# A change to a kernel

A Trainium2 kernel in Tile. Each change is traced through the code before it is run; then its result is given, and at the end why.

## The inputs

From the reference program:

~~~python
D_MODEL = 1024
BATCH = 1
SEQ = 1024
DEPTH = 1
NSA_HEADS = 8
NSA_KV_GROUPS = 2
NSA_HPG = NSA_HEADS // NSA_KV_GROUPS
NSA_HEAD_DIM = 64
N_NSA_BRANCH = 3
CMP_LEN = 32
CMP_STRIDE = 16
CMP_HIDDEN = 128
SLC_LEN = 64
SLC_TOPK = 16
WINDOW = 512
Q_BLOCK = 128
FORCE_SCORE = 1.0e4
GLA_HEADS = 4
GLA_DK = 64
GLA_DV = 128
GLA_GATE_RANK = 16
GLA_GATE_TAU = 16.0
GLA_CHUNK = 64
ROPE_THETA = 500000.0
ROPE_DIM = NSA_HEAD_DIM // 4
D_FF = (8 * D_MODEL + 3 * 256 - 1) // (3 * 256) * 256
EPS = 1e-6
NEG_INF = -1e30
NSA_Q_COLS = NSA_HEADS * NSA_HEAD_DIM
NSA_KV_COLS = N_NSA_BRANCH * 2 * NSA_KV_GROUPS * NSA_HEAD_DIM
NSA_GATE_COLS = NSA_HEADS * N_NSA_BRANCH
GLA_QK_COLS = GLA_HEADS * GLA_DK
GLA_V_COLS = GLA_HEADS * GLA_DV
MERGE_COLS = 2 * D_MODEL
IN_COLS = NSA_Q_COLS + NSA_KV_COLS + NSA_GATE_COLS + 2 * GLA_QK_COLS + 2 * GLA_V_COLS + GLA_GATE_RANK + MERGE_COLS
kernel_name = 'hybrid_nsa_gla_gated_merge_block'
_drawn_inputs = setup_inputs
def setup_inputs(seed: int = 0) -> dict:
    key = jax.random.key(seed)
    ks = jax.random.split(key, 20)
    L = DEPTH
    def nrm(k, shape, scale):
        return jax.random.normal(k, shape, jnp.float32) * scale
    flat_blk = CMP_LEN * NSA_HEAD_DIM
    return {
        'x': nrm(ks[0], (BATCH, SEQ, D_MODEL), 1.0),
        'norm_mix': 1.0 + nrm(ks[1], (L, D_MODEL), 0.02),
        'w_in': nrm(ks[2], (L, D_MODEL, IN_COLS), D_MODEL ** -0.5),
        'cmp_pe_k': nrm(ks[3], (L, CMP_LEN, NSA_HEAD_DIM), 0.1),
        'cmp_pe_v': nrm(ks[4], (L, CMP_LEN, NSA_HEAD_DIM), 0.1),
        'cmp_k_w1': nrm(ks[5], (L, flat_blk, CMP_HIDDEN), flat_blk ** -0.5),
        'cmp_k_w2': nrm(ks[6], (L, CMP_HIDDEN, NSA_HEAD_DIM), CMP_HIDDEN ** -0.5),
        'cmp_v_w1': nrm(ks[7], (L, flat_blk, CMP_HIDDEN), flat_blk ** -0.5),
        'cmp_v_w2': nrm(ks[8], (L, CMP_HIDDEN, NSA_HEAD_DIM), CMP_HIDDEN ** -0.5),
        'gla_gate_w2': nrm(ks[9], (L, GLA_GATE_RANK, GLA_QK_COLS), GLA_GATE_RANK ** -0.5),
        'gla_gate_b': nrm(ks[10], (L, GLA_QK_COLS), 0.1),
        'gla_norm': 1.0 + nrm(ks[11], (L, GLA_DV), 0.02),
        'w_up_nsa': nrm(ks[12], (L, NSA_Q_COLS, D_MODEL), NSA_Q_COLS ** -0.5),
        'w_up_gla': nrm(ks[13], (L, GLA_V_COLS, D_MODEL), GLA_V_COLS ** -0.5),
        'w_out': nrm(ks[14], (L, D_MODEL, D_MODEL), D_MODEL ** -0.5),
        'norm_ffn': 1.0 + nrm(ks[15], (L, D_MODEL), 0.02),
        'w_ffn_gate': nrm(ks[16], (L, D_MODEL, D_FF), D_MODEL ** -0.5),
        'w_ffn_up': nrm(ks[17], (L, D_MODEL, D_FF), D_MODEL ** -0.5),
        'w_ffn_down': nrm(ks[18], (L, D_FF, D_MODEL), D_FF ** -0.5),
        'norm_final': 1.0 + nrm(ks[19], (D_MODEL,), 0.02),
    }
def setup_inputs(seed=0):
    import zlib
    import numpy as np
    out = dict(_drawn_inputs(seed))
    spreads = {}
    factors = {'norm_mix': 3.578,
     'cmp_pe_k': 8.0,
     'cmp_pe_v': 20.92,
     'gla_gate_b': 3.536,
     'gla_norm': 7.603,
     'norm_ffn': 11.771,
     'norm_final': 8.021}
    for name, (base, spread) in spreads.items():
        noise = np.random.default_rng([zlib.crc32(name.encode()), seed]).standard_normal(out[name].shape)
        drawn = base * np.exp(spread * noise) if base else spread * noise
        out[name] = jnp.asarray(drawn.astype(out[name].dtype))
    for name, factor in factors.items():
        out[name] = (out[name] * factor).astype(out[name].dtype)
    return out
~~~

## The kernel

This version passes the check below. Parts that the changes do not touch are left out, as marked.

~~~python
from collections import deque
from contextlib import ExitStack
import numpy as np
import concourse.bass as bass
import concourse.tile as tile
from concourse import mybir
from concourse._compat import with_exitstack
F32 = mybir.dt.float32
F32R = mybir.dt.float32r
BF = mybir.dt.bfloat16
U8 = mybir.dt.uint8
AF = mybir.ActivationFunctionType
OP = mybir.AluOpType
AX = mybir.AxisListType.X
T, D, DFF = 1024, 1024, 2816
NK, NB, NF, NM = D // 128, T // 128, DFF // 128, D // 128
# ... lines 17 to 24 left out
NP, MH = NF // 2, NM // 2
# ... lines 26 to 58 left out
class Fill:
    def __init__(self):
        self.q, self.credit = deque(), 0.0
    def add(self, items):
        self.q.extend(items)
    def run(self, ns):
        self.credit += ns
        while self.q and self.credit > 0:
            cost, fn = self.q.popleft()
            self.credit -= cost
            fn()
        if not self.q:
            self.credit = 0.0
    def cost(self):
        return sum(c for c, _ in self.q)
    def flush(self):
        while self.q:
            self.q.popleft()[1]()
        self.credit = 0.0
PAIR, PMAX, PREP = 4, 3, 3
LAT, WAIT, LOADED = 155.0, 300.0, 1500.0
NBIG, NMID, NSMALL = 16, 10, 8
NU, FINE = 4, 3
class Plan:
    def __init__(self, brs, fill, unit):
        self.fill, self.unit = fill, unit
        self.t, self.free = 0.0, dict(A=0.0, D=0.0, P=0.0)
# ... lines 86 to 88 left out
        self.turns, self.pend = deque(), deque()
        self.scores = deque()
        self.prep = deque()
        self.known = {}
        seen = None
        for b in brs:
# ... lines 95 to 97 left out
            for fn, n in b.scores():
                self.scores.append((b, fn, n))
            b.ready = None
            ts = b.turns()
            for k, (fn, n) in enumerate(ts):
                self.turns.append((b, fn, n, k == len(ts) - 1))
        n = len(self.scores)
        self.prep = deque((g, i, n - k) for g, i, k in self.prep)
    def on(self, eng, ready, dur):
        self.free[eng] = max(self.free[eng], ready + LAT) + dur
        return self.free[eng]
    def prepare(self):
        u = self.prep.popleft()[:2]
        self.unit(*u)
        t = self.on("D", self.t, 404.0)
        t = self.on("P", t, 2061.0)
        t = self.on("D", t, 808.0)
        self.known[u] = self.on("P", t, 2748.0)
    def score_at(self):
        if not self.scores:
            return None
        b, fn, n = self.scores[0]
        u = (b.g, b.i)
        if self.prep and len(self.scores) <= self.prep[0][2] + PREP:
            self.prepare()
        held = 0 if b.br == 0 else 1
# ... lines 124 to 126 left out
    def score(self):
        b, fn, n = self.scores.popleft()
        fn()
# ... lines 130 to 135 left out
        self.s.pop(0)
        pf = self.p.pop(0) if b.br else 0.0
# ... lines 138 to 153 left out
    def turn(self):
        b, fn, n, last = self.turns.popleft()
        later = fn()
        self.t += 218.0 * n
        self.tb.pop(0)
# ... lines 159 to 165 left out
    def value_at(self):
        if not self.pend:
            return None
        t, _, _, b, _ = self.pend[0]
        return max(t, self.o) if b.br == 0 and b.j == 0 else t
    def value(self):
        _, later, n, b, last = self.pend.popleft()
# ... lines 173 to 178 left out
    def run(self):
        ops = dict(T=(self.turn_at, self.turn), S=(self.score_at, self.score), P=(self.value_at, self.value))
        while self.scores or self.turns or self.pend:
# ... lines 182 to 187 left out
            if self.fill.q and self.d <= self.t and nxt[0] > self.t + WAIT:
                cost, fn = self.fill.q.popleft()
                self.t += cost
                said = fn()
                if said == "pause":
                    self.d = self.on("A", self.t, 478.0) + LAT
                elif said in ("part", "load"):
                    self.d = self.t + (LOADED if said == "load" else LOADED / 2)
                    self.on("A", self.t + 2500.0, 1040.0)
                continue
            self.t = nxt[0] if not self.fill.q or nxt[0] <= self.t + WAIT else min(nxt[0], self.d)
@with_exitstack
def layer_kernel(ctx, tc, a, outT):
    nc = tc.nc
    V, S, P, PE, SP = nc.vector, nc.scalar, nc.gpsimd, nc.tensor, nc.sync
    cst = ctx.enter_context(tc.tile_pool(name="cst", bufs=1))
    edge = ctx.enter_context(tc.tile_pool(name="edge", bufs=1, side="right"))
    edge.tile([128, 120], F32, name="edge")
    dr = ctx.enter_context(tc.tile_pool(name="dr", bufs=1, space=bass.MemoryType.DRAM))
    wpool = tc.alloc_tile_pool(name="wp", bufs=1)
    mcst = tc.alloc_tile_pool(name="mcst", bufs=1)
    sb = tc.alloc_tile_pool(name="sb", bufs=1)
    rows = tc.alloc_tile_pool(name="rows", bufs=1, side="right")
    cur = dict(pool=sb, tag="b", bufs=NMID)
    banks = {}
    def psum(nm, **tags):
        if "open" in banks:
            banks["open"].close()
        banks["open"] = ExitStack()
        banks["pool"] = banks["open"].enter_context(
            tc.tile_pool(name=nm, bufs=1, space=bass.MemoryType.PSUM, reuse_waits="tile"))
# ... lines 219 to 221 left out
    ctx.callback(lambda: banks["open"].close())
    ctx.enter_context(tc.manual_schedule(engines={mybir.EngineType.PE}))
# ... lines 224 to 227 left out
    def ps_o():
        return bank("o")
# ... lines 230 to 234 left out
    def big(nm, dt=F32, shape=(1024,)):
        return sb.tile([128, *shape], dt, name=nm, tag="c", bufs=NBIG)
    def prob(nm, dt=F32, shape=(1024,)):
        return sb.tile([128, *shape], dt, name=nm, tag="p", bufs=4)
    def row(nm, dt=F32, shape=(1024,)):
        return rows.tile([128, *shape], dt, name=nm, tag="h", bufs=2 * NK)
    def mid(nm, dt=F32, shape=(512,)):
        return cur["pool"].tile([128, *shape], dt, name=nm, tag=cur["tag"], bufs=cur["bufs"])
    def small(nm, dt=F32, shape=(256,)):
        return sb.tile([128, *shape], dt, name=nm, tag="e", bufs=NSMALL)
    def tiny(nm, n, bufs=2):
        return sb.tile([128, n], F32, name=nm, bufs=bufs)
    def f(ap):
        return ap.bitcast(F32)
    def hs(hf):
        return slice(512 * hf, 512 * (hf + 1))
# ... lines 251 to 266 left out
    def load_consts():
        load(ident, a["consts"][:, CI:CI + 128])
        load(tri, a["consts"][:, CTRI:CTRI + 128])
        load(cmul, a["consts"][:, CMUL:CMUL + 64])
        load(ggain, a["gla_norm"])
        load(w2b, a["gla_w2b"])
        V.tensor_copy(identb, ident)
        t = big("cst1")
        load(t[:, :768], a["consts"][:, CMD:CMD + 768])
# ... lines 276 to 279 left out
        load(t[:, :64 * NLV], a["consts"][:, CLEV:CLEV + 64 * NLV])
        V.tensor_copy(lev.rearrange("p b n -> p (b n)"), t[:, :64 * NLV])
    def part(src, wh, wl, eng=None, wf=None):
# ... lines 283 to 285 left out
        S.activation(wh, wf, AF.Copy)
        (eng or V).tensor_tensor(wl, wf, f(wh), OP.subtract)
    def half_weights(src, o):
        n = min(4, src.shape[1] - o)
        wh = wpool.tile([128, 4, 128], F32R, name="wh", bufs=3)
        wl = wpool.tile([128, 4, 128], F32R, name="wl", bufs=3)
        part(*[t.rearrange("p a b -> p (a b)") for t in (src[:, o:o + n, :], wh[:, :n, :], wl[:, :n, :])], eng=P)
        return wh, wl
    def three(ps, wh, wl, xh, xl, first, last):
        PE.matmul(ps, wh, xh, start=first, stop=False)
        PE.matmul(ps, wh, xl, start=False, stop=False)
        PE.matmul(ps, wl, xh, start=False, stop=last)
    def dense(jobs, two=True, per=1, ready=None):
        w, out = dict(ready or {}), []
        def load(n, o):
            if n < len(jobs) and o < jobs[n][0].shape[1] and (n, o) not in w:
                w[n, o] = half_weights(jobs[n][0], o)
        def at(n):
            def getw(k):
                wh, wl = w[n, k // 4 * 4]
                return wh[:, k % 4, :], wl[:, k % 4, :]
            return getw
        out += [(0.0, lambda: load(0, 0)), (0.0, lambda: load(0, 4))]
        for n in range(len(jobs)):
            items = jobs[n][1](at(n))
            cut = (len(items) // 2 if two else 0) + 4 * per
            out.append((0.0, lambda n=n: load(n + 1, 0)))
            out += items[:cut]
            out.append((0.0, lambda n=n: load(n + 1, 4)))
            out += items[cut:]
        return out
    def products(getw, bank, xh, xl, w0, evac, fine=False):
        st, out, n = {}, [], len(xh)
        def at(k, i):
            if k + i == 0:
                st["p"] = bank()
            wh, wl = getw(w0 + k)
            w, x = ((wh, xh[k]), (wh, xl[k]), (wl, xh[k]))[i]
# ... lines 324 to 338 left out
    def rms_root(st, n, denom, r, tmp=None):
        v, q = [t[:, :n] for t in tmp or (tiny("nv", 32), tiny("nq", 32))]
        S.activation(q, st[:, :n], AF.Ln, scale=1.0 / denom, bias=eps)
        V.tensor_scalar(v, st[:, :n], -0.5 / denom, -0.5 * EPS, op0=OP.mult, op1=OP.add)
        S.activation(q, q, AF.Exp, scale=-0.5)
        V.tensor_mul(v, v, q)
        V.tensor_mul(v, v, q)
        V.scalar_tensor_tensor(r, v, 1.5, q, op0=OP.add, op1=OP.mult)
    def diagonals(r):
        n, part, out = r.shape[1], r, []
        for i in range(2):
            q = sb.tile([128, 4], F32R, name="rq", bufs=4)[:, :n]
            V.tensor_copy(q, part)
            dg = mid("dg", F32R, (4, 128))[:, :n, :]
# ... lines 353 to 362 left out
    def log_exp():
        tc.keep_in_program_order(S.preload_act_table_set("natural_log_exp_and_others"))
    def log_sigmoid(out, z):
        S.activation(out, z, AF.Abs)
        S.activation(out, out, AF.Exp, scale=-1.0)
        S.activation(out, out, AF.Ln, bias=1.0)
        V.scalar_tensor_tensor(out, z, 0.0, out, op0=OP.min, op1=OP.subtract)
# ... lines 370 to 372 left out
    log_exp()
    warm = prob("warm", BF)[:, :512]
    V.memset(warm, 0.0)
    wp = ps_d()
# ... lines 377 to 379 left out
    rbc = cst.tile([128, 1024], F32, name="rbc")
    rtok = mcst.tile([128, NB], F32, name="rtok")
    ssq = big("ssq")
    def load(dst, src):
        tc.keep_in_program_order(SP.dma_start(dst, src))
    for k in range(NK):
# ... lines 386 to 389 left out
        wh, wl = wh2[:, k % 2, :384], wl2[:, k % 2, :384]
        with tc.high_priority():
            load(xf[:, hs(0)], a["xT"][:, k, hs(0)])
            if k == 0:
                load(gains, a["gains"])
            load(wf, a["w_s"][:, k, :])
            load(xf[:, hs(1)], a["xT"][:, k, hs(1)])
            for hf in range(2):
                x, hi = xf[:, hs(hf)], th[:, hs(hf)]
                S.activation(hi, x, AF.Copy, scale=gains[:, 0, k:k + 1])
                if hf == 0:
                    S.activation(wh, wf, AF.Copy)
                V.scalar_tensor_tensor(tl[:, hs(hf)], x, gains[:, 0, k:k + 1], f(hi), op0=OP.mult, op1=OP.subtract)
                if hf == 0:
                    (P if k > 1 else V).tensor_tensor(wl, wf, f(wh), OP.subtract)
        w0.append((wh, wl))
        if k == 0:
            S.activation(ssq, xf, AF.Square)
        else:
            S.activation(xf, xf, AF.Square)
            if k < NK - 1:
                P.tensor_add(ssq, ssq, xf)
# ... lines 412 to 418 left out
    def scaled(dst, ps, hf, s=None):
        if s is None:
            V.tensor_mul(dst, ps, rbc[:, hs(hf)])
        else:
            V.scalar_tensor_tensor(dst, ps, s, rbc[:, hs(hf)], op0=OP.mult, op1=OP.mult)
    V.tensor_add(ssq, ssq, xf)
    ssh, ssl = big("ssh", F32R), big("ssl", F32R)
    for hf in range(2):
        S.activation(ssh[:, hs(hf)], ssq[:, hs(hf)], AF.Copy)
        V.tensor_tensor(ssl[:, hs(hf)], ssq[:, hs(hf)], f(ssh[:, hs(hf)]), OP.subtract)
    acc = [ps_m(), ps_m(), ps_t(), ps_t(), ps_t(), ps_t()]
    dst = [x[hf][:, i, :] for x, i in ((qg, 0), (qg, 1), (kg, 0)) for hf in range(2)]
    for k in range(NK):
        wh, wl = w0[k]
        for hf in range(2):
            for m in range(3):
                three(acc[2 * m + hf], wh[:, bs(m)], wl[:, bs(m)], hhf[hf][k], hlf[hf][k], k == 0, k == NK - 1)
    for n in range(2):
        S.activation(dst[n], acc[n], AF.Copy)
    def first_roots():
        for h, sp in enumerate((ps_o(), ps_d())):
            PE.matmul(sp, onesr, ssh[:, hs(h)], start=True, stop=False)
            PE.matmul(sp, onesr, ssl[:, hs(h)], start=False, stop=True)
            rms_root(sp, 512, float(D), rbc[:, hs(h)], [mid("nv"), mid("nq")])
        for n in (2, 3, 4, 5, 0, 1):
            scaled(dst[n], acc[n] if n > 1 else dst[n], n % 2, 0.125 if n < 4 else None)
    def root_turned():
        ps = ps_o()
        for b in range(NB):
            PE.matmul(ps[:, b:b + 1], rbc[0:1, bs(b)], ones[0:1, 0:1], start=True, stop=True)
        V.tensor_copy(rtok, ps[:, :NB])
    def proj(evac, bank=ps_m, fine=False):
        def make(getw):
            out = []
            for hf in range(2):
                out += products(getw, bank, hhf[hf], hlf[hf], 0,
                                lambda p, hf=hf: evac(p, hf), fine)
            return out
# ... lines 457 to 463 stand in the diff
        for k in range(NK):
            if k % per == 0:
                wh, wl = big("th", F32R), big("tl", F32R)
            o = (k % per) * ncol
            part(src[:, k, :], wh[:, o:o + ncol], wl[:, o:o + ncol], wf=mid("wt") if ncol > NA else None)
            parts.append((wh[:, o:o + ncol], wl[:, o:o + ncol]))
        for b in range(NB):
            ps = ps_t()[:, :ncol]
            for k, (wh, wl) in enumerate(parts):
                PE.matmul(ps, hh[k][:, bs(b)], wh, start=k == 0, stop=False)
                PE.matmul(ps, hh[k][:, bs(b)], wl, start=False, stop=False)
                PE.matmul(ps, hl[k][:, bs(b)], wh, start=False, stop=k == NK - 1)
            evac(ps, b, rtok[:, b:b + 1])
            for fn in after.get(b, []):
                fn()
    vs = [big(f"vs{i}", F32R, (2, 4, 128)) for i in range(4)]
    gz = mcst.tile([128, NB, 24], F32, name="gz")
    lr = mcst.tile([128, NB, 16], F32, name="lr")
    def evac_a(ps, b, rt):
        V.tensor_scalar(gz[:, b, :], ps[:, 256:280], rt, None, op0=OP.mult)
        V.tensor_scalar(lr[:, b, :], ps[:, 280:296], rt, None, op0=OP.mult)
        hi, lo = vs[b // 2][:, b % 2, :, :64], vs[b // 2][:, b % 2, :, 64:]
        src = ps[:, :256].rearrange("p (a d) -> p a d", a=4)
        S.activation(hi, src, AF.Copy, scale=rt)
        V.scalar_tensor_tensor(lo, src, rt, f(hi), op0=OP.mult, op1=OP.subtract)
    vgd = dr.tile([NB, 128, 512], F32, name="vgd")
    def evac_b(ps, b, rt):
        t = mid("vt")
        S.activation(t, ps, AF.Copy, scale=rt)
        SP.dma_start(vgd[b], t)
    token_proj(a["w_b"], 512, 2, evac_b)
    lsg = [None] * 4
    lrT = [small("lrT") for _ in range(4)]
    for t in lrT:
        P.memset(t[0:32, :], 1.0)
    def turn_rank(p):
        ps = ps_t()
# ... lines 501 to 503 left out
    def decay(p):
        z = mid("z")
        lsg[p] = mid("lsg", shape=(2, 256))
        ps = ps_d()
        for b in range(2):
            PE.matmul(ps[:, 256 * b:256 * (b + 1)], lrT[p][0:17, bs(b)], w2b, start=True, stop=True)
        S.activation(z, ps, AF.Copy)
        log_sigmoid(lsg[p].rearrange("p a b -> p (a b)"), z)
    st = [[mcst.tile([128, 256], F32, name=f"st{i}{j}") for j in range(2)] for i in range(2)]
    for i in range(2):
        for j in range(2):
            P.memset(st[i][j], 0.0)
# ... lines 516 to 518 left out
    XQ = [[prob("xq", shape=(4, 2, 2, 64)) for _ in range(2)] for _ in range(2)]
    for i in range(2):
        for g in range(2):
            P.memset(XQ[i][g], 0.0)
    def gla_prep(c):
# ... lines 524 to 527 left out
        ps = ps_o()
        for j in range(2):
            PE.matmul(ps[:, bs(j)], lsg[c // 2][:, c % 2, bs(j)], tri, start=True, stop=True)
        S.activation(cum.rearrange("p a b -> p (a b)"), ps[:, :256], AF.Copy)
        d["v"] = mid("vc")
# ... lines 533 to 537 left out
        for g, n in ((0, 4), (1, NLV - 4)):
            for i in range(4 * g, 4 * g + n):
                h = LEVELS[i]
                v = lv(cum, h)
                P.tensor_tensor(lv(xx[g][:, i - 4 * g], h), v,
                                v[:, :, :, h - 1:h].to_broadcast([128, 2, 64 // h, 2 * h]), OP.subtract)
            S.activation(xx[g][:, :n], xx[g][:, :n], AF.Abs)
            S.activation(xx[g][:, :n], xx[g][:, :n], AF.Exp, scale=-1.0)
            for i in range(4 * g, 4 * g + n):
# ... lines 547 to 552 left out
                P.tensor_tensor(x[:, :, :, :h], x[:, :, :, :h], lv(d["k"], h)[:, :, :, :h], OP.mult)
# ... lines 554 to 563 left out
        d["at"] = mid("at", shape=(2, 2, 128))
# ... lines 565 to 573 left out
            V.tensor_mul(d["at"][:, :, o, :], ps[:, :256].rearrange("p (j t) -> p j t", j=2),
                         ident[:, None, :].to_broadcast([128, 2, 128]))
# ... lines 576 to 578 left out
        ps = ps_t()
# ... lines 580 to 586 left out
    def gla_out(c):
# ... lines 588 to 594 left out
        ot = mid("ot", shape=(GH, 128))
        S.activation(ot.rearrange("p h t -> p (h t)"), po, AF.Copy)
        SP.dma_start(obd[:, :, bs(c)], ot)
        del CH[c]
    def gla_turn(c):
        d = CH[c]
        ps = ps_o()
# ... lines 602 to 604 left out
        S.activation(kt.rearrange("p a b -> p (a b)"), ps[:, :256], AF.Copy)
    def gla_state(c):
        d = CH[c]
        ps = ps_o()
# ... lines 609 to 611 left out
        for j in range(2):
            for o in range(2):
                r = slice(64 * o, 64 * o + 64)
                V.scalar_tensor_tensor(st[(c + 1) % 2][j][r, bs(o)], st[c % 2][j][r, bs(o)], d["ls"][r, j:j + 1],
                                       ps[r, 256 * j + 128 * o:256 * j + 128 * (o + 1)], op0=OP.mult, op1=OP.add)
    after = {2: [lambda: turn_rank(0)], 3: [lambda: decay(0)], 4: [lambda: turn_rank(1)],
             5: [lambda: decay(1), lambda: gla_prep(0)]}
    token_proj(a["w_a"], NA, 3, evac_a, after)
    gate = gz
    S.activation(gate, gz, AF.Exp, scale=-1.0)
    V.tensor_scalar(gate, gate, 1.0, None, op0=OP.add)
# ... lines 623 to 652 left out
    P.memset(kc, 0.0)
    vc = [[mcst.tile([128, 128], F32R, name=f"vc{g}{o}") for o in range(2)] for g in range(NG)]
    def compress_job(kv):
        d = {}
        def evac(p, hf):
            if hf == 0:
                d["s"] = [big("kst") for _ in range(NG)]
                d["w1"] = [big("w1", shape=(8, 128)) for _ in range(2)]
# ... lines 661 to 665 left out
            for g in range(NG):
                r = slice(64 * g, 64 * g + 64)
                t, bc = d["s"][g], rbc[r, hs(hf)]
                V.tensor_mul(t[0:64, hs(hf)], p[r, :], bc)
                if hf == 0:
                    V.tensor_mul(t[64:128, 0:511], p[r, 1:512], rbc[r, 1:512])
                else:
                    V.tensor_mul(t[64:128, 511:1023], p[r, :], bc)
            if hf == 0:
                b = d["b"] = mid("pb")[:, :128]
                V.tensor_scalar(b, d["w1"][0][:, 0, :], d["pe"][:, 0:1], None, op0=OP.mult)
                for j in range(1, 16):
                    V.scalar_tensor_tensor(b, d["w1"][j // 8][:, j % 8, :], d["pe"][:, j:j + 1], b,
                                           op0=OP.mult, op1=OP.add)
        def hidden(g):
            def fn():
# ... lines 682 to 695 left out
            return fn
        def turned():
# ... lines 698 to 701 left out
            P.memset(hd, 0.0)
            S.activation(hd[:, :128].rearrange("p (g n) -> p g n", g=NG)[:, :, 0:63],
                         ps[:, :128].rearrange("p (g n) -> p g n", g=NG)[:, :, 0:63], AF.Copy)
        def second():
# ... lines 706 to 715 left out
            for g in range(NG):
                src = ps[0:64, 64 * g:64 * (g + 1)]
                for o, v in enumerate(vc[g]):
                    r = slice(64 * o, 64 * o + 64)
                    V.tensor_scalar(v, ident, 0.0, None, op0=OP.mult)
                    S.activation(v[r, 0:64], src, AF.Copy)
                    V.tensor_tensor(v[r, 64:128], src, f(v[r, 0:64]), OP.subtract)
# ... lines 723 to 727 left out
    def key_job(br):
        def evac(p, hf):
            if hf == 0:
                ks[br] = [big(f"ks{br}{g}", F32R) for g in range(NG)]
            rc, rs = mid("rc"), mid("rs")
            SP.dma_start(rc, a["rope"][:, 0, hs(hf)])
            SP.dma_start(rs, a["rope"][:, 1, hs(hf)])
            kt, sw = mid("krt"), mid("ksw")
# ... lines 736 to 740 left out
            for g in range(NG):
                r, o = slice(64 * g, 64 * g + 64), slice(64 - 64 * g, 128 - 64 * g)
                k = ks[br][g]
                S.activation(k[r, hs(hf)], kt[r, :], AF.Copy)
                V.tensor_tensor(k[o, hs(hf)], kt[r, :], f(k[r, hs(hf)]), OP.subtract)
        return a["w_t"][6 + br], proj(evac)
    zd = dr.tile([20, 128, T], F32, name="zd")
    def gate_job(j, bank=ps_m, fine=False):
        def evac(p, hf):
            t = mid("zt")
            if j < 4:
                e = mid("ze")
                V.tensor_mul(t, p, rbc[:, hs(hf)])
                log_sigmoid(e, t)
                S.activation(e, e, AF.Exp)
                P.tensor_tensor(t, t, e, OP.mult)
            else:
                S.activation(t, p, AF.Copy)
                P.tensor_tensor(t, t, rbc[:, hs(hf)], OP.mult)
# ... lines 760 to 763 left out
    w1, w2 = dense([j1]), dense([key_job(0)])
    fill.add(dense([j0]) + w1[:7] + h0 + w1[7:16] + t0 + w1[16:] + s0 + w2[:7] + h1 + w2[7:16] + t1 + w2[16:] + s1
             + dense([key_job(1)] + [gate_job(j) for j in range(4)]))
    ratio = fill.cost() / (8 * (860 + 7 * 430 + 3220) + 1500)
    for cost in gla_stream():
        fill.run(cost * ratio)
    fill.flush()
# ... lines 771 to 773 left out
    fill.add(dense([query_job(g, j) for g in range(NG) for j in range(2)]))
    def squares(h, hf):
        tz, sq = prob("tz", shape=(2, 512)), mid("sq")
        SP.dma_start(tz[:, 0, :], obd[:, h, hs(hf)])
        SP.dma_start(tz[:, 1, :], zd[h, :, hs(hf)])
        qh, ql = mid("qh", F32R), mid("ql", F32R)
        S.activation(sq, tz[:, 0, :], AF.Square)
        S.activation(qh, sq, AF.Copy)
        P.tensor_tensor(ql, sq, f(qh), OP.subtract)
        return tz, qh, ql
    pieces = [(h, hf) for h in range(GH) for hf in range(2)]
    ahead = [squares(*pieces[0])]
    for n, (h, hf) in enumerate(pieces):
        if n + 1 < len(pieces):
            ahead.append(squares(*pieces[n + 1]))
        fill.run(4400)
        tz, *parts = ahead.pop(0)
        ps = ps_t()
        for i, t in enumerate(parts):
            PE.matmul(ps, onesr, t, start=i == 0, stop=i == 1)
        nv, nq = mid("nv"), mid("nq")
        rms_root(ps, 512, float(GDV), nq, [nv, nq])
        t = tz[:, 0, :]
        V.scalar_tensor_tensor(t, t, ggain, nq, op0=OP.mult, op1=OP.mult)
        V.tensor_mul(t, t, tz[:, 1, :])
        SP.dma_start(ob2[:, h, hs(hf)], t)
    fill.flush()
    psum("pp2", s=2, t=2, o=1, d=1)
    oa = [[None, None], [None, None]]
    spare = deque([ps_d])
# ... lines 804 to 806 left out
    fill.add(dense([gate_job(4 + j, ps_fill, True) for j in range(16)], per=FINE))
    UN = {}
    def unit(g, i):
# ... lines 810 to 816 left out
        P.tensor_mul(qa, qt, rp[:, 0:1, :].to_broadcast([128, 2, 128]))
        P.tensor_mul(qb, qb, rp[:, 1:2, :].to_broadcast([128, 2, 128]))
        P.tensor_add(qa, qa, qb)
        both = big("qs", F32R, (2, 2, 2, 128))
        qs = d["qs"] = [both[:, 0], both[:, 1]]
        for par in range(2):
# ... lines 823 to 825 left out
            P.tensor_tensor(qs[par][r, 1], qa[r], f(qs[par][r, 0]), OP.subtract)
            P.tensor_tensor(qs[par][o, 1], qa[r], f(qs[par][r, 0]), OP.subtract)
        d["gt"] = gate[:, i, 12 * g:12 * g + 12].rearrange("p (h b) -> p b h", b=3)
    class Branch:
# ... lines 830 to 875 left out
        def weigh(self, pars, ps, z):
# ... lines 877 to 880 left out
            for i, par in enumerate(pars):
                p = self.p[par] = ps[i]
                if par:
                    S.activation(p, p, AF.Copy, scale=r[:, i:i + 1])
# ... lines 885 to 913 left out
        def turned(self, pt, c):
            th, tl = mid("pth", F32R), mid("ptl", F32R)
            S.activation(th[:, :c], pt[:, :c], AF.Copy)
            V.tensor_tensor(tl[:, :c], pt[:, :c], f(th[:, :c]), OP.subtract)
            return th, tl
        def cmp_turn(self):
# ... lines 920 to 923 left out
            def later():
                d["o"] = ps_o()
# ... lines 926 to 948 left out
        def finish(self):
# ... lines 950 to 954 left out
            fo = mid("fo")
            S.activation(fo[0:64, :], po[64:128, :], AF.Copy)
# ... lines 957 to 963 left out
    ud = dr.tile([NM, 128, T], F32, name="ud")
    obh, obl = [], []
    def up_job(m):
        def make(getw):
            def evac(p, hf):
                t = mid("zt")
                S.activation(t, p, AF.Copy)
# ... lines 971 to 977 left out
    early = {}
    def load_ob(n):
        hf = n // 2
        for h in (2 * (n % 2), 2 * (n % 2) + 1):
# ... lines 982 to 986 left out
            S.activation(th, t, AF.Copy)
            (V if h % 2 else P).tensor_tensor(tl, t, f(th), OP.subtract)
        if n < 3:
            return "part"
        ups = dense([up_job(m) for m in range(NM - NU, NM)], per=FINE)
        n = len(ups) - 8 * FINE
        fill.add(ups[:n] + [(0.0, lambda: early.update({(0, o): half_weights(a["w_up"][0], o) for o in (0, 4)}))] + ups[n:])
        return "load"
    fill.add([(0.0, lambda n=n: load_ob(n)) for n in range(4)])
    Plan(brs, fill, unit).run()
    spare.extend([ps_t, ps_o])
    oah, oal = [], []
    for g in range(NG):
        for j in range(2):
            th, tl = big("oah", F32R), big("oal", F32R)
            for hf in range(2):
                S.activation(th[:, hs(hf)], oa[g][hf][:, j, :], AF.Copy)
                V.tensor_tensor(tl[:, hs(hf)], oa[g][hf][:, j, :], f(th[:, hs(hf)]), OP.subtract)
            oah.append(th)
            oal.append(tl)
    fill.flush()
    psum("pp3", m=7, o=1)
    mg = [[None] * NK for _ in range(2)]
    def merge_job(m):
        def make(getw):
            out, ps = [], {}
            for hf in range(2):
                def keep_ps(p, hf=hf):
                    ps[hf] = p
                def evac(p, hf=hf):
                    za, zb = mid("za"), mid("zb")
                    SP.dma_start(za, zd[4 + m, :, hs(hf)])
                    SP.dma_start(zb, zd[12 + m, :, hs(hf)])
                    if m >= NM - NU:
                        u = mid("u")
                        SP.dma_start(u, ud[m, :, hs(hf)])
                    S.activation(za, za, AF.Sigmoid)
                    S.activation(zb, zb, AF.Sigmoid)
                    if m >= NM - NU:
                        P.tensor_tensor(zb, u, zb, OP.mult)
                    else:
                        V.tensor_mul(zb, ps[hf], zb)
                    V.tensor_mul(za, za, p)
                    V.tensor_add(za, za, zb)
                    t = mg[hf][m] = row("mg", F32R, (2, 512))
                    S.activation(t[:, 0, :], za, AF.Copy)
                    V.tensor_tensor(t[:, 1, :], za, f(t[:, 0, :]), OP.subtract)
                if m < NM - NU:
                    out += products(getw, ps_m, [t[:, hs(hf)] for t in obh], [t[:, hs(hf)] for t in obl], 4, keep_ps)
                out += products(getw, ps_m, [t[:, hs(hf)] for t in oah], [t[:, hs(hf)] for t in oal], 0, evac)
            return out
        return a["w_up"][m][:, 0:4 if m >= NM - NU else 8, :], make
    fill.add(dense([merge_job(m) for m in range(NM)], ready=early))
    fill.flush()
# ... lines 1041 to 1047 stand in the diff
    def out_job(hf, m):
        def make(getw):
            def evac(p):
                xv = XN[hf, m] = mid("xn")
                sq = mid("sacc")
                SP.dma_start(xv, a["xT"][:, m, hs(hf)])
                V.tensor_add(xv, p, xv)
                S.activation(sq, xv, AF.Square)
                S.dma_start(x1d[hf][m], xv)
                if m == 0:
                    sacc[hf] = sq
                else:
                    V.tensor_add(sacc[hf], sacc[hf], sq)
            return products(getw, ps_m, [t[:, 0, :] for t in mg[hf]],
                            [t[:, 1, :] for t in mg[hf]], 0, evac)
        return a["w_out"][m], make
    def split(src, th, tl, eng):
        S.activation(th, src, AF.Copy)
        eng.tensor_tensor(tl, src, f(th), OP.subtract)
    def total(st, sq, r, tmp=None):
        for i, t in enumerate(sq):
            PE.matmul(st, ones, t, start=i == 0, stop=i == len(sq) - 1)
        rms_root(st, 512, float(D), r, tmp or [mid("nv"), mid("nq")])
    XB = {}
    def normed(hf, m):
        t = XN[hf, m]
        V.scalar_tensor_tensor(t, t, gains[:, 1, m:m + 1], rbc[:, hs(hf)], op0=OP.mult, op1=OP.mult)
        return t
    def first_blocks():
        for m in range(NM):
            t = normed(0, m)
            b = XB["11" if m < MH else "21", m % MH] = fa.tile([128, 2, 512], F32R, name="xb", tag="xb", bufs=8)
            split(t, b[:, 0, :], b[:, 1, :], V)
    log_exp()
    fill.add(dense([out_job(0, m) for m in range(NM)], False))
    fill.flush()
    work = dense([out_job(1, m) for m in range(NM)], False)
    fill.add(work[:11] + [(900.0, lambda: total(ps_o(), [sacc[0]], rbc[:, hs(0)])), (0.0, first_blocks)] + work[11:])
    fill.flush()
# ... lines 1087 to 1093 stand in the diff
    def t2_block(j):
        b11, b12, b22 = XN[0, j], XN[1, j], XN[1, MH + j]
        V.tensor_sub(b11, b12, b11)
        t2 = XN["T2", j] = mid("t2")
        V.tensor_sub(t2, b22, b11)
        block("T2", j, t2, V)
    def t1_block(j):
        block("T1", j, XN[0, j], V)
        V.tensor_sub(XN[1, j], XN[1, MH + j], XN[1, j])
    def t3_block(j):
        block("T3", j, XN[1, j], V)
        V.tensor_sub(XN[0, MH + j], XN[0, MH + j], XN["T2", j])
    def t4_block(j):
        block("T4", j, XN[0, MH + j], V)
    MAKE = [(second_block, j + MH * n) for j in range(MH) for n in range(2)]
    MAKE += [(fn, j) for fn in (t2_block, t1_block, t3_block, t4_block) for j in range(MH)]
# ... lines 1110 to 1116 stand in the diff
                for o in range(2):
                    t = self.raw[f"{i + 1}{o + 1}"] = fa.tile([128, 512], F32, name="wr", tag="wr", bufs=8)
                    SP.dma_start(t, self.src[2 * self.p + i][:, 4 * o:4 * o + 4, :].rearrange("p a b -> p (a b)"))
        def sums(self, nm):
            r = self.raw
            if nm not in r:
                x, y = dict(S1=("21", "22"), S2=("S1", "11"), S3=("11", "21"), S4=("12", "S2"))[nm]
                x, y = self.sums(x), self.sums(y)
# ... lines 1125 to 1138 stand in the diff
                xh, xl = XB[x, k][:, 0, :], XB[x, k][:, 1, :]
                ps, c = self.ps[bank], slice(128 * k, 128 * k + 128)
                PE.matmul(ps, wh[:, c], xh, start=first and k == 0, stop=False, skip_group_check=not first)
                PE.matmul(ps, wh[:, c], xl, start=False, stop=False, skip_group_check=not first)
                PE.matmul(ps, wl[:, c], xh, start=False, stop=k == MH - 1, skip_group_check=not first)
        def copy(self, nm, bank):
            t = self.s[nm] = mid("sc")
            S.activation(t, self.ps[bank], AF.Copy)
        def after(self, what):
            s, ps = self.s, self.ps
            if what.startswith("="):
                self.done(self.p, what[1:], None, ps.pop(what[1:]))
            elif what.startswith("copy"):
                self.copy(what[4], what[5])
            if what == "11":
                V.tensor_add(s["1"], ps.pop("B"), s["1"])
                self.done(self.p, "11", s.pop("1"), None)
            elif what == "copy3A":
                P.tensor_tensor(s["3"], s["3"], s.pop("5"), OP.add)
                self.done(self.p, "22", s.pop("3"), None)
            elif what == "12":
                V.tensor_add(s["2"], ps.pop("C"), s["2"])
                self.done(self.p, "12", s.pop("2"), None)
            elif what == "21":
                self.done(self.p, "21", None, ps.pop("A"))
    SEVEN = (("11", "11", "A", True, "copy1A"), ("12", "21", "B", True, "11"), ("S2", "T2", "A", False, "copy2A"),
             ("S1", "T1", "C", True, "copy5C"), ("S3", "T3", "A", False, "copy3A"), ("S4", "22", "C", False, "12"),
             ("22", "T4", "A", False, "21"))
    EIGHT = (("11", "11", "11", True, ""), ("12", "21", "11", False, "=11"), ("21", "11", "21", True, ""),
             ("22", "21", "21", False, "=21"), ("11", "12", "12", True, ""), ("21", "12", "22", True, ""),
             ("12", "22", "12", False, "=12"), ("22", "22", "22", False, "=22"))
    actd = [[dr.tile([128, 512], F32, name="actd") for _ in range(7)] for _ in range(NP)]
    G, U = {}, {}
    def gated(p, blk, t, ps):
        if t is None:
            t = mid("g")
        S.activation(t, t if ps is None else ps, AF.Silu)
        G[p, blk] = t
    def raised(p, blk, t, ps):
        g = G.pop((p, blk))
        if t is None:
            t = g
        V.tensor_mul(t, g, t if ps is None else ps)
        U[blk] = t
        d, dma = actd[p], (S if p == NP - 1 else SP).dma_start
        if blk in ("11", "21", "22"):
            dma(d[dict([("11", 0), ("21", 1), ("22", 5)])[blk]], t)
        if "11" in U and "12" in U:
            t1 = U["T1"] = mid("t1")
            V.tensor_sub(t1, U["12"], U.pop("11"))
            dma(d[3], t1)
        if "22" in U and "T1" in U and "T2" not in U:
            t2 = U["T2"] = mid("t2")
            V.tensor_sub(t2, U["22"], U["T1"])
            dma(d[2], t2)
        if "22" in U and "12" in U:
            t3 = U.pop("12")
            P.tensor_tensor(t3, U.pop("22"), t3, OP.subtract)
            dma(d[4], t3)
        if "21" in U and "T2" in U:
            t4 = mid("t4")
            P.tensor_tensor(t4, U.pop("21"), U["T2"], OP.subtract)
            dma(d[6], t4)
            U.clear()
    pairs = []
    for p in range(NP):
        pairs += [Pair(a["w_gate"], p, gated), Pair(a["w_upf"], p, raised)]
    todo = [(q, s) for n in (0, 4) for q in pairs[:2] for s in EIGHT[n:n + 4]] + [(q, s) for q in pairs[2:] for s in SEVEN]
# ... lines 1207 to 1227 stand in the diff
    fb = tc.alloc_tile_pool(name="fb", bufs=1, side="right", reuse_waits="tile")
    x1, wd, split_w = {}, {}, {}
    sums = [[], []]
    H = [slice(0, 256), slice(256, 512)]
    def plus(blk, mp, ps, c=slice(0, 512)):
        xv = x1[blk, mp][:, c]
        V.tensor_add(xv, xv, ps[:, c])
    def square(blk, mp, n, add=True, c=slice(0, 512)):
        sq = mid("sq")
        S.activation(sq[:, c], x1[blk, mp][:, c], AF.Square)
        if add and sums[n]:
            V.tensor_add(sums[n][0], sums[n][0], sq)
        else:
            sums[n].append(sq)
    def store(blk, mp, hf, c=slice(0, 512)):
        m = mp + (MH if blk[0] == "2" else 0)
        xv, at = x1[blk, mp][:, c], slice(512 * hf + c.start, 512 * hf + c.stop)
        V.scalar_tensor_tensor(xv, xv, gains[:, 2, m:m + 1], rbc[:, at], op0=OP.mult, op1=OP.mult)
        SP.dma_start(outT[:, m, at], xv)
    room = fb.tile([128, 512], F32, name="wd", tag="wd21", bufs=NP)
    def load_wd(nm, p):
        if (nm, p) not in wd:
            t = wd[nm, p] = room if (nm, p) == ("21", 0) else fb.tile([128, 512], F32, name="wd", tag="wd" + nm, bufs=NP)
            SP.dma_start(t, a["w_down"][p][int(nm[1]) - 1][int(nm[0]) - 1])
        return wd[nm, p]
    def load_x1(blk, mp):
        t = x1[blk, mp] = mid("x1")
        m, hf = mp + (MH if blk[0] == "2" else 0), int(blk[1]) - 1
        SP.dma_start(t, x1d[hf][m])
    def weight(n, p):
        if n == 0 and p < 3:
            t = fa.tile([128, 512], F32, name="wr", tag="wr", bufs=8)
# ... lines 1260 to 1262 left out
        if n in (1, 4):
            w12 = fa.tile([128, 512], F32, name="wr", tag="wr", bufs=8)
# ... lines 1265 to 1271 left out
        if n == 4:
            s3 = wd.pop(("21", p))
# ... lines 1274 to 1279 left out
    def both_halves(p, eng):
        wh, wl = split_w[p] = [fb.tile([128, 512], F32R, name="wd", tag="wd" + nm, bufs=NP) for nm in ("21", "11")]
        split(weight(6, p), wh, wl, eng)
    def operands(n, p, h=None):
        c = slice(0, 512) if h is None else H[h]
        ar = fa.tile([128, 512], F32, name="ar", tag="wr", bufs=8)
        SP.dma_start(ar[:, c], actd[p][n][:, c])
        x = fa.tile([128, 2, 512], F32R, name="xb", tag="xb", bufs=8)
        if h is None:
            wh = wpool.tile([128, 512], F32R, name="wh", bufs=3)
            wl = wpool.tile([128, 512], F32R, name="wl", bufs=3)
            split(weight(n, p), wh, wl, P)
        else:
            if p not in split_w:
                both_halves(p, P)
            wh, wl = split_w[p]
        split(ar[:, c], x[:, 0, c], x[:, 1, c], V)
        return wh, wl, x[:, 0, c], x[:, 1, c]
    def roots(n, c=slice(0, 512)):
# ... lines 1299 to 1302 left out
        rms_root(st, w, float(D), rbc[:, 512 * n + c.start:512 * n + c.stop],
                 [fa.tile([128, 512], F32, name="nv", tag="ws", bufs=4) for _ in range(2)])
    ALL = 4
    BANK = "ABABABA"
    OUT = ("11", "11", "12", "22", "22", "12", "21")
    todo = [(n, p) for n in range(7) for p in range(NP if n < 6 else ALL)]
    todo += [(6, p, h) for h in range(2) for p in range(ALL, NP)]
    ready, ps = deque(), {}
    at = {}
    def when(i, fn, *args):
        at.setdefault(i, []).append(lambda: fn(*args))
    def finish_second(i):
        for mp in range(MH):
# ... lines 1316 to 1318 left out
        for k in range(2 * MH):
            when(i + 3 + k, store, "21"[k // MH] + "2", k % MH, 1)
    def finish_half(i, h):
        for mp in range(MH):
# ... lines 1323 to 1326 left out
        for k in range(2 * MH):
            when(i + 5 + k // 2, store, "12"[k // MH] + "1", k % MH, 0, H[h])
    with tc.manual_schedule(engines={mybir.EngineType.SP}):
        for i in range(3):
            ready.append(operands(*todo[i]))
        q.after(s[4])
        psum("pp4", m=8)
        log_exp()
        for i, (n, p, *h) in enumerate(todo):
            if p == 0:
                if n in (0, 1, 3):
                    ps[BANK[n]] = [ps_m() for _ in range(MH)]
                if n in (0, 1, 2, 6):
                    for mp in range(MH):
                        when(i + mp + (0 if n == 6 else 3), load_x1, ("11", "12", "22", 0, 0, 0, "21")[n], mp)
            if i + 3 < len(todo):
                ready.append(operands(*todo[i + 3]))
            if n == 6 and p < ALL and not h:
                both_halves(p + ALL, V)
            wh, wl, xh, xl = ready.popleft()
            for fn in at.pop(i, ()):
                fn()
# ... lines 1349 to 1353 left out
            for mp in range(MH):
# ... lines 1355 to 1357 left out
                PE.matmul(dst, wh[:, c], xh, start=first and p == 0, stop=False, skip_group_check=not first)
                PE.matmul(dst, wh[:, c], xl, start=False, stop=False, skip_group_check=not first)
                PE.matmul(dst, wl[:, c], xh, start=False, stop=p == NP - 1, skip_group_check=not first)
            if p == NP - 1 and n < 5:
                for mp in range(MH):
# ... lines 1363 to 1369 left out
        for i in sorted(at):
            for fn in at[i]:
                fn()
    fa.release()
    fb.release()
    wpool.release()
# ... lines 1376 to 1420 left out
~~~

## The check

Each version is built for the chip and then run in the instruction-level simulator with its race detector on. The run must end, and the outputs must be finite and agree with the reference within bounds. A version can fail by a data race, a semaphore race, a deadlock, NaN or inf, wrong values, a read of memory that it has not written, or a refusal by the build. The simulator fills memory that was never written with NaN and refuses most reads of bytes that still belong to an earlier tile. Tile gives a tile its slot at its first write; tiles of one tag take their slots in the order in which the code first writes them, while other ready work may be reordered; a deadlock over slots is found when the kernel is built.

## Change 1, to the kernel above

~~~diff
--- before.py
+++ after.py
@@ -457,7 +457,7 @@
         return make
     fill = Fill()
     work = dense([(a["w_t"][3], proj(lambda p, hf: scaled(kg[hf][:, 1, :], p, hf)))])
-    fill.add(work[:8] + [(900.0, first_roots)] + work[8:] + [(400.0, root_turned)])
+    fill.add(work[:5] + [(900.0, first_roots)] + work[5:] + [(400.0, root_turned)])
     fill.flush()
     def token_proj(src, ncol, per, evac, after={}):
         parts = []
@@ -1041,7 +1041,7 @@
     sb.release()
     mcst.release()
     fa = tc.alloc_tile_pool(name="fa", bufs=1, reuse_waits="tile")
-    cur.update(pool=fa, tag="t", bufs=24)
+    cur.update(pool=fa, tag="t", bufs=23)
     x1d = [[dr.tile([128, 512], F32, name="x1d") for _ in range(NM)] for _ in range(2)]
     sacc = [None, None]
     XN = {}
@@ -1087,7 +1087,7 @@
     rows.release()
     fr = tc.alloc_tile_pool(name="fr", bufs=1, side="right", reuse_waits="tile")
     def block(nm, j, t, eng, tag=None):
-        b = XB[nm, j] = fr.tile([128, 2, 512], F32R, name="xt", tag="x" + (tag or nm), bufs=MH)
+        b = XB[nm, j] = (fa if nm == "T3" else fr).tile([128, 2, 512], F32R, name="xt", tag="x" + (tag or nm), bufs=MH)
         split(t, b[:, 0, :], b[:, 1, :], eng)
     def second_block(m):
         block(("12", "22")[m // MH], m % MH, normed(1, m), V, "T4" if m < MH else None)
@@ -1110,7 +1110,7 @@
     class Pair:
         def __init__(self, src, p, done):
             self.src, self.p, self.done = src, p, done
-            self.w, self.ps, self.s = {}, {}, {}
+            self.w, self.ps, self.s, self.kept = {}, {}, {}, {}
         def load(self):
             self.raw = {}
             for i in range(2):
@@ -1125,14 +1125,21 @@
                 t = r[nm] = fa.tile([128, 512], F32, name="ws", tag="ws", bufs=4)
                 V.tensor_tensor(t, x, y, OP.add if nm == "S1" else OP.subtract)
             return r[nm]
+        def early(self):
+            for nm in ("11", "12", "21", "22"):
+                t = fa.tile([128, 2, 512], F32R, name="w8", tag="xT3", bufs=MH)
+                split(self.raw[nm], t[:, 0, :], t[:, 1, :], P)
+                self.kept[nm] = t[:, 0, :], t[:, 1, :]
         def prep(self, step, eng=P):
+            if self.kept:
+                return
             t = self.sums(step[0])
             wh = wpool.tile([128, 512], F32R, name="wh", bufs=3)
             wl = wpool.tile([128, 512], F32R, name="wl", bufs=3)
             split(t, wh, wl, eng)
             self.w = dict(self.w, **{step[0]: (wh, wl)})
         def product(self, nm, x, bank, first, after):
-            wh, wl = self.w.pop(nm)
+            wh, wl = self.kept[nm] if self.kept else self.w.pop(nm)
             if first:
                 self.ps[bank] = ps_m()
             for k in range(MH):
@@ -1207,21 +1214,28 @@
     loads = deque(pairs)
     for _ in range(2):
         loads.popleft().load()
+    pairs[0].early()
     def prepare(i):
         if i < len(todo):
             q, s = todo[i]
             if s is SEVEN[0] and loads or i == 10:
                 loads.popleft().load()
             q.prep(s, V if 3 <= i < 21 else P)
-    prepare(0)
-    prepare(1)
+    for i in range(4, 7):
+        prepare(i)
+    order = ExitStack()
     for i, (q, s) in enumerate(todo):
-        prepare(i + 2)
+        if i == 0:
+            order.enter_context(tc.manual_schedule(engines={mybir.EngineType.DVE}))
+        if i == 21:
+            order.close()
+        if i + 2 > 6:
+            prepare(i + 2)
         q.product(*s)
+        if i == 0:
+            total(ps_o(), [sacc[1]], rbc[:, hs(1)])
         if i < len(todo) - 1:
             q.after(s[4])
-        if i == 0:
-            total(ps_o(), [sacc[1]], rbc[:, hs(1)])
         for fn, j in MAKE[i:i + 1] if i < 16 else MAKE[2 * i - 16:2 * i - 14]:
             fn(j)
     fr.release()
~~~

### Trace

1. Hunks in order.
 - Hunk 1: `first_roots` moves from after 8 entries of `work` to after 5 (PE order, `ps_o`, `ps_d`, `rbc`).
 - Hunk 2: pool `fa`, tag "t", goes from 24 to 23 slots of 2 KiB.
 - Hunk 3: T3 blocks move from `fr` to `fa`, tag "xT3", 4 slots of 4 KiB.
 - Hunk 4: `Pair` gains `kept`.
 - Hunk 5: `early()` splits four raw weights into four "w8" tiles of tag "xT3"; `prep` returns at once when `kept` is filled; `product` reads `kept`.
 - Hunk 6: `pairs[0].early()` is called; `prepare(4..6)` runs up front; DVE is put under `manual_schedule` for i = 0 to 20; `total` moves ahead of `q.after`.

2. Hunk 1: could `rbc` be read before it is written? `work` starts with two loads and an empty load, so `work[:5]` holds two product entries. The evacuation `scaled(kg...)` reads `rbc`. How many matmuls one entry holds is in left-out lines of `products`. The move is to an earlier place, though, so every reader that came after `first_roots` still does. `first_roots` needs `ssh`, `ssl`, `acc` and `dst[0]`, `dst[1]`, all issued before `work`. Its `ps_o` and `ps_d` are not the `ps_m` bank of the open products. Nothing fails here.

3. Step indices. `todo` puts pair 0 `EIGHT[0:4]` at i = 0..3, pair 1 at 4..7, pair 0 `EIGHT[4:8]` at 8..11, pair 1 at 12..15, and `SEVEN` from 16. `MAKE` puts `second_block` at 0..7, `t2_block` at 8..11, `t1_block` at 12..15, `t3_block` at 16 and 17 (two each), and `t4_block` at 18 and 19.

4. Tag "xT3": do the w8 tiles and the T3 blocks collide? Four w8 tiles are written first and fill the four slots. Pair 0 last reads them at i = 11. T3 blocks are first written at i = 16, and T3 is first read by the "S3" step at i = 20. All earlier accessors precede in code, so the slots come free in time.

5. `kept` names: `EIGHT` asks for "11", "12", "21", "22", and `early` writes exactly these from `self.raw`, filled by `load()` before the call. The split's ScalarE copy and GpSimd subtract use SBUF only, which is legal. Pair 0 is the only pair with `kept`, and it has no `SEVEN` step, so no sum such as "S2" is looked up there.

6. The "wh"/"wl" slots (3): `prepare(4)`, `(5)`, `(6)` fill three. At i = 5 `prepare(7)` takes the slot of step 4, whose product is already issued. `prepare(8..11)` return early. At i = 8 `prepare(10)` still calls `loads.popleft().load()` before `q.prep`; pair 0's raw tiles were read out by `early`, so four "wr" slots are free. At i = 10 `prepare(12)` finds two of three slots done with. No stall.

7. `total` before `q.after`: `EIGHT[0]` has after "", for which `after` does nothing. `rbc[:, hs(1)]` is still written before `second_block(0)`. Harmless.

8. Space: `fa` grows by 16 − 2 = 14 KiB while `fr` shrinks by 16. The `cst` total and the weight lines of `fb` are partly left out, so the sum beside `fb` cannot be formed.

9. Tag "t" with 23 slots: how many tiles live at once? `out_job` does `xv = XN[hf, m] = mid("xn")`, for 2 halves × 8 m = 16 tiles. `normed` works in place. The `sacc` tiles and the nv/nq pair of `total` have done their last reads by i = 0. The rest are counted by hand:
 - i = 1: `"=11"` calls `gated` with t None, `t = mid("g")`: 17.
 - i = 3: `"=21"`: another, 18.
 - i = 5 and 7: `raised` reuses both as `U["11"]` and `U["21"]`: still 18.
 - i = 8: `t2 = XN["T2", j] = mid("t2")` for j = 0: 19. i = 9: 20.
 - i = 10: `"=12"` takes a g, 21; `t2_block(2)`, 22.
 - i = 11: `"=22"` takes a g, 23; then `t2_block(3)` asks for tile 24.

10. Has any of the 23 had its last access before that request? Taken group by group:
 - `XN[0, 0..3]`: read again by `block("T1", j, XN[0, j], V)` at i = 12..15.
 - `XN[1, 0..3]`: read in `t1_block`'s `V.tensor_sub(XN[1, j], XN[1, MH + j], XN[1, j])`, and written there.
 - `XN[1, 4..7]`: read by the same line.
 - `XN[0, 4..7]`: read in `t3_block` and `t4_block`.
 - T2 tiles 0..2: read in `t3_block` by `V.tensor_sub(XN[0, MH + j], XN[0, MH + j], XN["T2", j])`.
 - `U["11"]`: read at i = 14 by `V.tensor_sub(t1, U["12"], U.pop("11"))`.
 - `U["21"]`: read at i = 15 by the P subtract into t4, which needs U's T2, a V result.
 - G "12" and "22": read by `V.tensor_mul(t, g, ...)` at i = 14 and 15.
 
 So all 23 are live. With 24 slots the request fitted exactly; that agrees with the constant in the passing code.

11. Could other work run ahead to free a slot? `t1_block(0)` does not depend on T2 tile 3: it would free `XN[0, 0]` and `XN[1, 4]`. A free scheduler could issue it first. Hunk 6, however, enters `tc.manual_schedule(engines={mybir.EngineType.DVE})` at i = 0 and closes it at i = 21, so at i = 11 the Vector instructions stand in code order. `V.tensor_sub(t2, b22, b11)` is the first write of tile 24, and waits for a slot. Every release listed in step 10 needs a Vector instruction that stands behind it, either directly or through its result. The ScalarE half of T1's split may run, but its V subtract still holds `XN[0, 0]`. With Vector in code order from i = 0 to 20, no later Vector instruction of those steps could pass it.

12. Could the order of first writes of tag "t" change that? G "22" is written by ScalarE from PE results whose operands ("22" blocks) are done by i = 7, and it precedes T2 tile 3 in code. It takes the 23rd slot either way. If T2 tile 3 came first, G "22" would wait instead, but that order is not the one the code writes.

13. Remaining places: "x12"-type blocks share tag "xT4" with T4. Their last reads are at i = 12 to 13 and T4 is written at 18, so that is unaffected. `order.close()` comes at i = 21 and is reached, since `todo` is longer.

14. Weighing. The slot cycle at i = 11 is certain on every schedule that keeps Vector in code order. The space total stays open and the other checks closed. The forecast is a deadlock over the slots of tag "t" in `fa`, found when the kernel is built: T2 tile 3 waits for a slot that only later Vector instructions could release.

Verdict before the run: it deadlocks (chance of passing: 5 in 100).

### Result

The version deadlocked.

~~~text
DeadlockException: Deadlock detected!
Tile wr_10592 (needed by I-10593, InstDMACopy from kernel.py::1119) is waiting for a slot of tag 'wr' (without tag= or offset=, a tile's tag is its name) of pool 'fa' (bufs=8); all of that tag's slots are held by wr_10266, wr_10270, wr_10452, wr_10454, wr_10456, wr_10458, wr_10588, wr_10590.
Tile t2_10541 (needed by I-10542, InstTensorTensor from kernel.py::1098) is waiting for a slot of tag 't' of pool 'fa' (bufs=23); all of that tag's slots are held by g_10337, g_10372, g_10514, g_10538, t2_10474, t2_10493, t2_10517, xn_10004, xn_10048, xn_10092, xn_10136, xn_10168, xn_9480, xn_9523, xn_9567, xn_9611, xn_9655, xn_9699, xn_9743, xn_9775, xn_9873, xn_9916, xn_9960.
Tile wh_10620 (needed by I-10622, InstActivation from kernel.py::1065) is waiting for a slot of tag 'wh' (without tag= or offset=, a tile's tag is its name) of pool 'wp' (bufs=3); all of that tag's slots are held by wh_10546, wh_10567, wh_10596.
If the tiles on a line above must be live at the same time, raise bufs= for their tag or give some of them another tag.
  line 1430, in kernel: with tile.TileContext(nc, schedule_with_timeline_sim=True) as tc:
~~~

## Trying a fix

Steps 9 to 11 found it: t2_10541 is T2 tile 3, and the 23 holders of tag 't' are those counted there. The wr and wh lines follow from Vector stopping. Running t1_block(0) before t2_block(3) frees two holders without enlarging fa.

~~~diff
--- before.py
+++ after.py
@@ -1108,4 +1108,5 @@
     MAKE = [(second_block, j + MH * n) for j in range(MH) for n in range(2)]
     MAKE += [(fn, j) for fn in (t2_block, t1_block, t3_block, t4_block) for j in range(MH)]
+    MAKE[11], MAKE[12] = MAKE[12], MAKE[11]
     class Pair:
         def __init__(self, src, p, done):
~~~

At i = 11 the 23 tiles fit; t1_block(0) then ends the lives of XN[0, 0] and XN[1, 4], so T2 tile 3 at i = 12 makes 22. Block 0 of T2 was made at i = 8, and T2 is first multiplied at i = 18, so the swap keeps every dependency. No byte is added. What remains open is the space beside fb and whether 23 slots serve the left-out lines of the down projection; both look likely to hold. Chance of passing: 80 in 100.

The patched version passed the check.

The run confirms that swapping entries 11 and 12 of `MAKE` removes the slot cycle with 23 slots and DVE in code order; it was not run on a chip. The patch cures the fault, adds no ordering edge and keeps every hunk of the change. It gives up only the place of T2 block 3, now one step later. At i = 11 all 23 slots are still taken, so there is no slack. No hunk of the change was tested alone.

## Why change 1 failed

The deciding rule comes from the code and the message together: a slot is given at a tile's first write, so with DVE in code order a first write on Vector must not need a slot whose release depends on a later Vector instruction.

The passing kernel was protected by `bufs=24`, which fits the count exactly. Its Vector order was also free, though no run shows whether that alone would have been enough with 23 slots.

On a chip. The build stops while the instructions are being ordered, so no program exists and nothing reaches a chip.

The trace in hindsight. The forecast was right. Step 9's count, step 10's release list and step 11's Vector order decided it.

Step 6 is false in "finds two of three slots done with": by i = 10 the products of steps 4, 5, 6 and 7 are all issued, so all three slots are done with. Its "No stall" stopped at `prepare(12)`; the `wh` and `wr` waits that the message also lists were not followed, and likely stem from the `t2` wait.

The patched version adds no bytes and passed, so the space total that step 8 left open fits, and the move of `first_roots` in step 2 does no harm under the check.

To carry over. When a change lowers a tag's `bufs` or fixes an engine's order, count the tag's live tiles at each first write that an engine in code order makes. If the slots are full there, check whether any holder can be released without an instruction that stands later on that engine.
